# A change to a kernel

A Trainium2 kernel in Tile. Each change is traced through the code before it is run; then its result is given, and at the end why.

## The inputs

From the reference program:

~~~python
D_MODEL = 1024
BATCH = 1
SEQ = 1024
DEPTH = 1
FOX_HEADS = 8
FOX_HEAD_DIM = 64
FOX_WIDTH = FOX_HEADS * FOX_HEAD_DIM
Q_BLOCK = 128
GLA_HEADS = 4
GLA_KEY_DIM = 64
GLA_VAL_DIM = 128
GLA_K_WIDTH = GLA_HEADS * GLA_KEY_DIM
GLA_V_WIDTH = GLA_HEADS * GLA_VAL_DIM
GLA_GATE_RANK = 16
GLA_TAU = 16.0
GLA_CHUNK = 64
POOL_WINDOWS = (2, 4, 8, 16)
POOL_GROUPS = len(POOL_WINDOWS)
POOL_GROUP_DIM = 128
POOL_WIDTH = POOL_GROUPS * POOL_GROUP_DIM
N_BRANCHES = 3
RMS_EPS = 1e-6
IN_SPLITS = (FOX_WIDTH, FOX_WIDTH, FOX_WIDTH, FOX_HEADS,
             GLA_K_WIDTH, GLA_K_WIDTH, GLA_V_WIDTH, GLA_GATE_RANK,
             POOL_WIDTH,
             FOX_WIDTH, GLA_V_WIDTH, POOL_WIDTH,
             N_BRANCHES * D_MODEL)
IN_WIDTH = sum(IN_SPLITS)
kernel_name = 'hybrid_fox_gla_pool_gated_block'
_drawn_inputs = setup_inputs
def setup_inputs(seed: int = 0) -> dict:
    key = jax.random.key(seed)
    ks = jax.random.split(key, 18)
    f32 = jnp.float32
    def nrm(k, shape, std):
        return jax.random.normal(k, shape, f32) * std
    return {
        'x': nrm(ks[0], (BATCH, SEQ, D_MODEL), 1.0),
        'c': nrm(ks[1], (BATCH, D_MODEL), 1.0),
        'w_ada': nrm(ks[2], (DEPTH, D_MODEL, 3 * D_MODEL), 0.5 * D_MODEL ** -0.5),
        'b_ada': nrm(ks[3], (DEPTH, 3 * D_MODEL), 0.01),
        'g_pre': 1.0 + nrm(ks[4], (DEPTH, D_MODEL), 0.1),
        'g_post': 1.0 + nrm(ks[5], (DEPTH, D_MODEL), 0.1),
        'w_in': nrm(ks[6], (DEPTH, D_MODEL, IN_WIDTH), D_MODEL ** -0.5),
        'b_forget': 2.0 + nrm(ks[7], (DEPTH, FOX_HEADS), 0.5),
        'w_gla_gate': nrm(ks[8], (DEPTH, GLA_GATE_RANK, GLA_K_WIDTH), GLA_GATE_RANK ** -0.5),
        'b_gla_gate': nrm(ks[9], (DEPTH, GLA_K_WIDTH), 0.1),
        'g_gla_norm': 1.0 + nrm(ks[10], (DEPTH, GLA_V_WIDTH), 0.1),
        'w_pool': nrm(ks[11], (DEPTH, POOL_GROUPS, POOL_GROUP_DIM, POOL_GROUP_DIM), POOL_GROUP_DIM ** -0.5),
        'pool_scale': 1.0 + nrm(ks[12], (DEPTH, POOL_WIDTH), 0.1),
        'w_br_fox': nrm(ks[13], (DEPTH, FOX_WIDTH, D_MODEL), FOX_WIDTH ** -0.5),
        'w_br_gla': nrm(ks[14], (DEPTH, GLA_V_WIDTH, D_MODEL), GLA_V_WIDTH ** -0.5),
        'w_br_pool': nrm(ks[15], (DEPTH, POOL_WIDTH, D_MODEL), POOL_WIDTH ** -0.5),
        'w_out': nrm(ks[16], (DEPTH, D_MODEL, D_MODEL), D_MODEL ** -0.5),
    }
def setup_inputs(seed=0):
    import zlib
    import numpy as np
    out = dict(_drawn_inputs(seed))
    spreads = {}
    factors = {'b_ada': 4.411, 'b_gla_gate': 5.77, 'g_gla_norm': 2.82, 'pool_scale': 3.156}
    for name, (base, spread) in spreads.items():
        noise = np.random.default_rng([zlib.crc32(name.encode()), seed]).standard_normal(out[name].shape)
        drawn = base * np.exp(spread * noise) if base else spread * noise
        out[name] = jnp.asarray(drawn.astype(out[name].dtype))
    for name, factor in factors.items():
        out[name] = (out[name] * factor).astype(out[name].dtype)
    return out
~~~

## The kernel

This version passes the check below. Parts that the changes do not touch are left out, as marked.

~~~python
from contextlib import ExitStack
import concourse.bass as bass
import concourse.tile as tile
from concourse import bass_utils, mybir
from concourse.masks import make_identity
from concourse._compat import with_exitstack
F32 = mybir.dt.float32
F32R = mybir.dt.float32r
U32 = mybir.dt.uint32
AF = mybir.ActivationFunctionType
ALU = mybir.AluOpType
AX = mybir.AxisListType
PSUM = bass.MemoryType.PSUM
P = 128
S = 1024
D = 1024
HALF = 512
NK = D // P
EPS = 1e-6
C_FQ, C_FK, C_FV, C_FF = 0, 512, 1024, 1536
C_GQ, C_GK, C_GV, C_LR = 1544, 1800, 2056, 2568
C_PU, C_ZF, C_ZG, C_ZP, C_M = 2584, 3096, 3608, 4120, 4632
@with_exitstack
def kernel_body(
# ... lines 25 to 27 left out
    c: bass.AP,
    w_ada: bass.AP,
    b_ada: bass.AP,
    g_pre: bass.AP,
# ... lines 32 to 44 left out
):
    nc = tc.nc
    V, A, G, T = nc.vector, nc.scalar, nc.gpsimd, nc.tensor
    def pool(name, bufs=1, side="left", space=None):
        kw = dict(name=name, bufs=bufs, reuse_waits="tile")
        if space is not None:
            kw["space"] = space
        else:
            kw["side"] = side
        return tc.tile_pool(**kw)
    def open_pool(name, **kw):
        stack = ExitStack()
        return stack.enter_context(pool(name, **kw)), stack
    def after(later, earlier):
        tc.add_manual_dep(later.ins, earlier.ins.name,
                          mybir.DependencyInfo(mybir.DependencyClass.NoSync, mybir.DependencyReason.DATA),
                          reason="issue order")
    def halves():
        return ((0, slice(0, HALF)), (1, slice(HALF, S)))
    cst = ctx.enter_context(pool("cst"))
    wp, wp_stack = open_pool("wp")
    ps_acc = ctx.enter_context(pool("ps_acc", bufs=2, space=PSUM))
    BANKS = {"a": 2, "b": 1, "c": 2, "d": 1}
    def bank(tag, name, shape=(P, HALF)):
        if tag == "acc":
            return ps_acc.tile(list(shape), F32, tag="acc", name=name, bufs=2)
        return ps_acc.tile(list(shape), F32, tag=tag, name=name, bufs=BANKS[tag])
    dram = ctx.enter_context(tc.tile_pool(name="dram", bufs=1, space=bass.MemoryType.DRAM))
    def spill(name, n):
        return [dram.tile([P, S], F32, tag=f"{name}{j}", name=f"{name}{j}") for j in range(n)]
# ... lines 75 to 80 left out
    fc_dram = dram.tile([8, S], F32, tag="fc_d", name="fc_d")
    v_dram = [dram.tile([S, 256], F32, tag=f"v_d{b}", name=f"v_d{b}") for b in range(2)]
    hp, hp_stack = open_pool("hp")
    def const(shape, name, dt=F32):
        return cst.tile(shape, dt, tag=name, name=name)
    def split(raw, hi, lo, scale=1.0, E=None):
        i = A.activation(hi, raw, AF.Copy, scale=scale)
        if scale == 1.0:
            j = (E or V).tensor_tensor(out=lo, in0=raw, in1=hi.bitcast(F32), op=ALU.subtract)
        else:
            j = V.scalar_tensor_tensor(
                out=lo, in0=raw, scalar=scale, in1=hi.bitcast(F32), op0=ALU.mult, op1=ALU.subtract
            )
        return i, j
    def wtile(tag, name, dt=F32R, shape=(P, NK, P)):
        return wp.tile(list(shape), dt, tag=tag, name=name, bufs=1 if tag == "wr" else 3)
    def load_w(src, name):
        raw = wtile("wr", f"wr_{name}", F32)
        nc.sync.dma_start(raw, src.rearrange("(k p) e -> p k e", p=P))
        hi, lo = wtile("wh", f"wh_{name}"), wtile("wl", f"wl_{name}")
        split(raw, hi, lo)
        return hi, lo
    def load_w_in(col, name):
        return load_w(w_in[0, :, col : col + P], name)
    def load_w_256(src, name):
        parts = []
        for kh in range(2):
            rows = src[kh * 512 : (kh + 1) * 512, :].rearrange("(k p) e -> p k e", p=P)
            raw = wtile("wr", f"wr_{name}{kh}", F32, (P, 4, 256))
            nc.sync.dma_start(raw, rows)
            hi, lo = (wtile(t, f"{t}_{name}{kh}", shape=(P, 4, 256)) for t in ("wh", "wl"))
            split(raw, hi, lo)
            parts.append((hi, lo))
        return parts
    def mm3(ps, wh, wl, rh, rl, first, last):
        T.matmul(ps, wh, rh, start=first, stop=False)
        T.matmul(ps, wh, rl, start=False, stop=False)
        T.matmul(ps, wl, rh, start=False, stop=last)
    hh, hl = [], []
    def proj_T(col, name, evac, tag_pool=None):
        wh, wl = load_w_in(col, name)
        for i, hs in halves():
            ps = ps_acc.tile([P, HALF], F32, tag="acc", name=f"ps_{name}{i}")
            for k in range(NK):
                mm3(ps, wh[:, k, :], wl[:, k, :], hh[k][:, hs], hl[k][:, hs], k == 0, k == NK - 1)
            with tc.high_priority():
                evac(i, hs, ps)
    def proj_N256(col, name, evac):
        parts = load_w_256(w_in[0, :, col : col + 256], name)
        for st in range(S // P):
            sl = slice(st * P, (st + 1) * P)
            ps = ps_acc.tile([P, 256], F32, tag="acc", name=f"ps_{name}{st}")
            for k in range(NK):
                wh, wl = parts[k // 4]
                wh, wl = wh[:, k % 4, :], wl[:, k % 4, :]
                T.matmul(ps, hh[k][:, sl], wh, start=(k == 0), stop=False)
                T.matmul(ps, hh[k][:, sl], wl, start=False, stop=False)
                T.matmul(ps, hl[k][:, sl], wh, start=False, stop=(k == NK - 1))
            with tc.high_priority():
                evac(st, ps)
    shr, shr_stack = open_pool("shr", side="right")
    XT = ["x0", "x1", "x2", "x3", "x4", "x5"]
    GT = ["g0", "g1", "g2", "g3"]
    def sh(tag, name, shape=(P, S), dt=F32):
        return shr.tile(list(shape), dt, tag=tag, name=name, bufs=3 if tag == "t" else 1)
    for tag in GT + XT + ["t"] * 3:
        sh(tag, f"{tag}_")
    gq, gk, cum = [None] * 2, [None] * 2, [None] * 2
    gla_c, gla_c_stack = open_pool("gla_c", side="right")
    gmask = gla_c.tile([P, 6, 64], F32, tag="gmask", name="gmask")
    sel4 = gla_c.tile([P, 4, P], F32R, tag="sel4", name="sel4")
    wg_sb = gla_c.tile([16, 256], F32, tag="wg_sb", name="wg_sb")
    ident = const([P, P], "ident")
    make_identity(nc, ident)
    c32 = const([P, 1], "c32")
    G.memset(c32, 1.0 / 32.0)
    one_col = const([P, 1], "one_col")
    V.memset(one_col, 1.0)
    colv = const([P, 64], "colv")
    b_f = const([64, 1], "b_f")
    V.memset(b_f, 0.0)
    sc = const([P, NK], "sc")
    modc = const([P, 3, NK], "modc")
    LV = [16, 8, 4, 2]
    G.memset(gmask, 1.0)
# ... lines 166 to 168 left out
        G.affine_select(out=m, in_=m, pattern=[[-2 * b, n], [0, b]], base=0, channel_multiplier=1,
                        compare_op=ALU.is_ge, fill=0.0)
        G.affine_select(out=m, in_=m, pattern=[[2 * b, n], [0, b]], base=b - 1, channel_multiplier=-1,
                        compare_op=ALU.is_ge, fill=0.0)
    for li, top in ((4, 1), (5, 0)):
        m = gmask[:, li, :]
        G.affine_select(out=m, in_=m, pattern=[[-2, 64]], base=0, channel_multiplier=1,
                        compare_op=ALU.is_ge, fill=0.0)
        G.affine_select(out=m, in_=m, pattern=[[2, 64]], base=top, channel_multiplier=-1,
                        compare_op=ALU.is_ge, fill=0.0)
    for h in range(4):
        V.tensor_copy(sel4[:, h, :], ident[:, 32 * h : 32 * h + 1].to_broadcast([P, P]))
    st_pool, st_stack = open_pool("start", side="right")
    vec = st_pool.tile([32, P], F32, tag="vec", name="vec")
    vec2 = st_pool.tile([10, P], F32, tag="vec2", name="vec2")
    def rows(eng, tile_, dst, n, src):
        eng.dma_start(tile_[dst : dst + n, :], src.rearrange("o (t p) -> (o t) p", p=P))
    rows(nc.scalar, vec, 0, 8, c)
    rows(nc.scalar, vec, 8, 16, b_ada[:, 0 : 2 * D])
    rows(nc.scalar, vec, 24, 8, g_pre)
    wa = []
    def load_wa(kt):
        parts = []
        for z in range(2):
            col = z * D + kt * P
            t = sh((GT + ["t"] * 3)[(2 * kt + z) % 7], f"wa{kt}{z}", (P, NK, P))
            nc.sync.dma_start(t, w_ada[0, :, col : col + P].rearrange("(k p) e -> p k e", p=P))
            parts.append(t)
        wa.append(parts)
    xn = [st_pool.tile([P, D], F32, tag=f"xn{st}", name=f"xn{st}") for st in range(8)]
    def load_x(st):
        nc.sync.dma_start(xn[st], x[0, st * P : (st + 1) * P, :])
    for st in range(4):
        load_x(st)
    load_wa(0)
    for st in range(4, 8):
        load_x(st)
    xT = [hp.tile([P, S], F32, tag=(f"hl{k + 1}" if k < 7 else "hh7"), name=f"xT{k}") for k in range(NK)]
    ss = st_pool.tile([P, 8], F32, tag="ss", name="ss")
    def norm_x(hf):
        hs = slice(hf * HALF, (hf + 1) * HALF)
        sl = slice(4 * hf, 4 * hf + 4)
        for st in range(4 * hf, 4 * hf + 4):
            junk = hp.tile([P, D], F32, tag=f"hh{5 + st % 2}", name=f"junk{st}")
            if st % 2 == 0:
                A.activation(junk, xn[st], AF.Square, accum_out=ss[:, st : st + 1])
            else:
                V.tensor_tensor_reduce(out=junk, in0=xn[st], in1=xn[st], scale=1.0, scalar=0.0,
                                       op0=ALU.mult, op1=ALU.add, accum_out=ss[:, st : st + 1])
        V.tensor_scalar(out=ss[:, sl], in0=ss[:, sl], scalar1=1.0 / D, scalar2=EPS, op0=ALU.mult, op1=ALU.add)
        A.activation(ss[:, sl], ss[:, sl], AF.Sqrt)
        V.reciprocal(ss[:, sl], ss[:, sl])
        pR = bank("da"[hf], f"pR{hf}", (P, 4, P))
        for j in range(4):
            T.matmul(pR[:, j, :], ss[:, 4 * hf + j : 4 * hf + j + 1].to_broadcast([P, P]), ident, start=True, stop=True)
        A.copy(rT[:, hs], pR.rearrange("p a b -> p (a b)"))
    def transpose_x(hf, k0, k1):
        hs = slice(hf * HALF, (hf + 1) * HALF)
        for kt in range(k0, k1):
            px = bank((("a", "a", "c", "c"), ("c", "c", "acc", "acc"))[hf][kt % 4], f"px{kt}{hf}")
            for j in range(4):
                T.transpose(px[:, j * P : (j + 1) * P], xn[4 * hf + j][:, kt * P : (kt + 1) * P], ident)
            if kt % 2 == 0:
                A.copy(xT[kt][:, hs], px)
            else:
                V.tensor_copy(xT[kt][:, hs], px)
    def start_w(col, name, tags):
        raw = wtile(("wh", "wl")[name == "gk0"], f"wr_{name}", F32)
        nc.sync.dma_start(raw, w_in[0, :, col : col + P].rearrange("(k p) e -> p k e", p=P))
        hi = sh(tags[0], f"wh_{name}", (P, NK, P), F32R)
        lo = sh(tags[1], f"wl_{name}", (P, NK, P), F32R)
        return raw, hi, lo
    def split_w(w, k0, k1):
        raw, hi, lo = w
        split(raw[:, k0:k1, :], hi[:, k0:k1, :], lo[:, k0:k1, :])
    def modulation(kt):
        if kt > 0 and kt + 2 < NK:
            load_wa(kt + 2)
        pr = bank("b", f"pr{kt}", (P, 2, P))
        for z in range(2):
            for k in range(NK):
                j = k % 4
                T.matmul(pr[32 * j : 32 * j + 32, z, :], sc[:, k : k + 1].to_broadcast([P, 32]), wa[kt][z][:, k, :],
                         start=(k < 4), stop=(k >= 4))
        ar = st_pool.tile([P, 2, P], F32, tag="ar", name=f"ar{kt}", bufs=2)
        A.copy(ar, pr)
        pt = bank("d", f"pt{kt}", (P, 2, P))
        for j in range(2):
            T.transpose(pt[:, j, :], ar[:, j, :], ident)
        mc = st_pool.tile([P, 2], F32, tag="mc", name=f"mc{kt}", bufs=2)
        V.tensor_reduce(mc, pt.rearrange("p a (g r) -> p a g r", r=32)[:, :, :, 0], axis=AX.X, op=ALU.add)
        V.tensor_tensor(out=modc[:, 0, kt : kt + 1], in0=mc[:, 0:1], in1=bsh[:, kt : kt + 1], op=ALU.add)
        V.tensor_tensor(out=mc[:, 1:2], in0=mc[:, 1:2], in1=bsc[:, kt : kt + 1], op=ALU.add)
        V.scalar_tensor_tensor(out=modc[:, 1, kt : kt + 1], in0=mc[:, 1:2], scalar=1.0,
                               in1=gpre[:, kt : kt + 1], op0=ALU.add, op1=ALU.mult)
    def modulate(kt):
        hh.append(hp.tile([P, S], F32R, tag=f"hh{kt}", name=f"hh{kt}"))
        hl.append(hp.tile([P, S], F32R, tag=f"hl{kt}", name=f"hl{kt}"))
        for hf, hs in halves():
            E = V if kt < 2 else G
            E.tensor_tensor(out=xT[kt][:, hs], in0=xT[kt][:, hs], in1=rT[:, hs], op=ALU.mult)
            ht = st_pool.tile([P, HALF], F32, tag="ht", name=f"ht{kt}{hf}", bufs=3)
            V.tensor_scalar(out=ht, in0=xT[kt][:, hs], scalar1=modc[:, 1, kt : kt + 1],
                            scalar2=modc[:, 0, kt : kt + 1], op0=ALU.mult, op1=ALU.add)
            split(ht, hh[kt][:, hs], hl[kt][:, hs])
    transpose_x(0, 0, NK)
    rT = st_pool.tile([P, S], F32, tag="xn0", name="rT")
    pc = bank("d", "pc", (P, 32))
    T.transpose(pc, vec, ident[0:32, 0:32])
    V.tensor_copy(colv[:, 0:32], pc)
    cv, bsh, bsc, gpre = colv[:, 0:8], colv[:, 8:16], colv[:, 16:24], colv[:, 24:32]
    th8 = st_pool.tile([P, 8], F32, tag="th8", name="th8")
    A.activation(th8, cv, AF.Tanh, scale=0.5)
    sc8 = st_pool.tile([P, 8], F32, tag="sc8", name="sc8")
    V.scalar_tensor_tensor(out=sc8, in0=th8, scalar=1.0, in1=cv, op0=ALU.add, op1=ALU.mult)
    V.tensor_scalar(out=sc, in0=sc8, scalar1=0.5, scalar2=None, op0=ALU.mult)
    norm_x(0)
    modulation(0)
    norm_x(1)
    transpose_x(1, 0, 2)
    wn = st_pool.tile([P, NK, 64], F32, tag="wn", name="wn")
    V.memset(wn, 0.0)
    nc.sync.dma_start(wn[:, :, 0:16], w_in[0, :, C_LR : C_LR + 16].rearrange("(k p) e -> p k e", p=P))
    nc.sync.dma_start(wn[:, :, 32:40], w_in[0, :, C_FF : C_FF + 8].rearrange("(k p) e -> p k e", p=P))
    wnr = st_pool.tile([P, NK, P], F32R, tag="wnr", name="wnr")
    split(wn[:, 0:2, :], wnr[:, 0:2, 0:64], wnr[:, 0:2, 64:128])
    wq = start_w(C_GQ, "gq0", ("x3", "x4"))
    wk = start_w(C_GK, "gk0", ("x5", "x2"))
    nc.sync.dma_start(b_f[32:40, :], b_forget.rearrange("o e -> e o"))
    rows(nc.sync, vec2, 0, 4, g_gla_norm)
    rows(nc.sync, vec2, 4, 4, pool_scale)
    rows(nc.sync, vec2, 8, 2, b_gla_gate)
    nc.sync.dma_start(wg_sb, w_gla_gate[0])
    load_wa(1)
    load_wa(2)
    modulate(0)
    split_w(wq, 0, 2)
    split_w(wk, 0, 2)
    transpose_x(1, 2, 4)
    modulation(1)
    ps_q = [bank("acc", f"ps_gq0{i}") for i in range(2)]
    ps_n = [bank("a", f"ps_n{i}") for i in range(2)]
    ps_k = [bank("c", f"ps_gk0{i}") for i in range(2)]
    pc2 = bank("d", "pc2", (P, 10))
    T.transpose(pc2, vec2, ident[0:10, 0:10])
    V.tensor_copy(colv[:, 32:42], pc2)
    ggn, psc, bgate = colv[:, 32:36], colv[:, 36:40], colv[:, 40:42]
    def first_products(kt):
        f, l = kt == 0, kt == NK - 1
        for i, hs in halves():
            if f:
                T.matmul(ps_n[i], wnr[:, kt, :], hh[kt][:, hs], start=True, stop=False)
            T.matmul(ps_n[i][0:64, :], wnr[:, kt, 0:64], hl[kt][:, hs], start=False, stop=False)
            if not f:
                T.matmul(ps_n[i], wnr[:, kt, :], hh[kt][:, hs], start=False, stop=l)
        for (_, wh, wl), pss in ((wq, ps_q), (wk, ps_k)):
            for i, hs in halves():
                mm3(pss[i], wh[:, kt, :], wl[:, kt, :], hh[kt][:, hs], hl[kt][:, hs], f, l)
    transpose_x(1, 4, NK)
    for kt in range(NK):
        if kt == 0:
            modulate(1)
            split(wn[:, 2:NK, :], wnr[:, 2:NK, 0:64], wnr[:, 2:NK, 64:128])
        if kt % 2 == 0 and kt + 2 < NK:
            split_w(wq, kt + 2, kt + 4)
            split_w(wk, kt + 2, kt + 4)
        if kt + 2 < NK:
            modulation(kt + 2)
        if 0 < kt < NK - 1:
            modulate(kt + 1)
        first_products(kt)
    SCL = 0.125
    def evac_q(p):
        return lambda i, hs, ps: A.activation(gq[p][:, hs], ps, AF.Copy, scale=SCL)
    def evac_k(p):
        return lambda i, hs, ps: A.copy(gk[p][:, hs], ps)
    for p in range(2):
        gq[p], gk[p], cum[p] = (sh(XT[3 * p + n], f"{nm}{p}") for n, nm in enumerate(("gq", "gk", "cum")))
    lrf = sh("t", "lrf", (64, S))
    lrT = lrf[0:16, :]
    ffx = lrf
    for i, hs in halves():
        evac_q(0)(i, hs, ps_q[i])
        evac_k(0)(i, hs, ps_k[i])
        nt = st_pool.tile([64, HALF], F32, tag="nt", name=f"nt{i}", bufs=2)
        A.copy(nt, ps_n[i][64:128, :])
        V.tensor_tensor(out=lrT[:, hs], in0=ps_n[i][0:16, :], in1=nt[0:16, :], op=ALU.add)
        V.scalar_tensor_tensor(out=ffx[32:40, hs], in0=ps_n[i][32:40, :], scalar=b_f[32:40, :], in1=nt[32:40, :],
                               op0=ALU.add, op1=ALU.add)
    def log_sigmoid(xt, n, name, tag):
        w = xt.shape[-1]
        e = sh(tag[0], f"{name}e", (P, w))[n, :]
        a = sh(tag[1], f"{name}a", (P, w))[n, :]
        l = sh(tag[2], f"{name}l", (P, w))[n, :]
        V.scalar_tensor_tensor(out=e, in0=xt, scalar=-1.0, in1=xt, op0=ALU.mult, op1=ALU.min)
        A.activation(e, e, AF.Exp)
        A.activation(l, e, AF.Ln, bias=1.0)
        V.tensor_scalar(out=a, in0=e, scalar1=1.0, scalar2=-1.0, op0=ALU.add, op1=ALU.add)
        V.tensor_tensor(out=a, in0=a, in1=e, op=ALU.subtract)
        V.scalar_tensor_tensor(out=l, in0=xt, scalar=0.0, in1=l, op0=ALU.min, op1=ALU.subtract)
        V.tensor_tensor(out=l, in0=l, in1=a, op=ALU.add)
        return l
    st_stack.close()
    ogla = [None] * 4
    gt_, gt_stack = open_pool("gla_tail", side="right")
    gp, gp_stack = open_pool("gla", side="right")
    def forget_logs():
        r8 = slice(32, 40)
        lf = log_sigmoid(ffx[r8, :], r8, "lf", GT[0:3])
        fcum = sh(GT[3], "fcum", (64, S))
        V.tensor_tensor_scan(out=fcum[r8, :], data0=one_col[r8, :].to_broadcast([8, S]), data1=lf, initial=0.0,
                             op0=ALU.mult, op1=ALU.add)
        nc.sync.dma_start(fc_dram, fcum[r8, :])
    vg = [[None] * 8 for _ in range(2)]
    def evac_vg(b):
        def f(st, ps):
            t = gp.tile([P, 256], F32, tag="vg", name=f"vg{b}{st}", bufs=10)
            A.copy(t, ps)
            vg[b][st] = t
        return f
    def evac_vf(b):
        def f(st, ps):
            t = gp.tile([P, 256], F32, tag="vf", name=f"vf{b}{st}", bufs=3)
            A.copy(t, ps)
            nc.sync.dma_start(v_dram[b][st * P : (st + 1) * P, :], t)
        return f
    msq = [gt_.tile([P, HALF], F32, tag=f"msq{p}", name=f"msq{p}") for p in range(2)]
    def gates(p):
        xt = sh(GT[3], f"lx{p}")
        for i, hs in halves():
            ps = bank("b", f"psl{p}{i}")
            T.matmul(ps, wg_sb[:, p * P : (p + 1) * P], lrT[:, hs], start=True, stop=True)
            A.activation(xt[:, hs], ps, AF.Identity, bias=bgate[:, p : p + 1])
        l = log_sigmoid(xt, slice(0, P), f"gl{p}", GT[0:3])
        V.tensor_scalar(out=l, in0=l, scalar1=1.0 / 16.0, scalar2=None, op0=ALU.mult)
        for cc in range(8):
            cs = slice(cc * P, (cc + 1) * P)
            V.tensor_tensor_scan(out=cum[p][:, cs], data0=one_col.to_broadcast([P, P]), data1=l[:, cs], initial=0.0,
                                 op0=ALU.mult, op1=ALU.add)
    qbd = []
    for i in range(3):
        t = gp.tile([P, 4, 2, 64], F32, tag=f"qbd{i}", name=f"qbd{i}")
        G.memset(t, 0.0)
        qbd.append(t)
    scs = []
    for i in range(2):
        t = gp.tile([P, 4, P], F32, tag=f"scs{i}", name=f"scs{i}")
        G.memset(t, 0.0)
        scs.append(t)
    qrot = [0]
    srot = [0]
    state = [None, None]
    def level_ops(p, hs, b, uid):
        n = HALF // (2 * b)
        cv4 = cum[p][:, hs].rearrange("p (n t b) -> p n t b", t=2, b=b)
        q4 = gq[p][:, hs].rearrange("p (n t b) -> p n t b", t=2, b=b)
        ref = cv4[:, :, 0, b - 1 : b].to_broadcast([P, n, b])
        e = gp.tile([P, n, 2, b], F32, tag="e", name=f"e{uid}", bufs=2)
        G.tensor_tensor(out=e[:, :, 0, :], in0=ref, in1=cv4[:, :, 0, :], op=ALU.subtract)
        G.tensor_tensor(out=e[:, :, 1, :], in0=cv4[:, :, 1, :], in1=ref, op=ALU.subtract)
        A.activation(e, e, AF.Exp)
        kt_ = gp.tile([P, HALF], F32, tag="kt_", name=f"kt{uid}", bufs=2)
        V.tensor_tensor(out=kt_, in0=gk[p][:, hs], in1=e.rearrange("p n t b -> p (n t b)"), op=ALU.mult)
        qb = next_qbd()
        for h in range(2):
            r = slice(64 * h, 64 * h + 64)
            if b <= 64:
                nb = 64 // b
# ... lines 437 to 443 left out
    def next_qbd():
        t = qbd[qrot[0] % 3]
        qrot[0] += 1
        return t
    def last_ops(p, hs, uid):
# ... lines 449 to 451 left out
        e = gp.tile([P, HALF // 2], F32, tag="e", name=f"eo{uid}", bufs=2)
        V.tensor_tensor(out=e, in0=cv2[:, :, 1], in1=cv2[:, :, 0], op=ALU.subtract)
        A.activation(e, e, AF.Exp)
        kt_ = gp.tile([P, HALF // 2, 2], F32, tag="kt_", name=f"ko{uid}", bufs=2)
        V.tensor_tensor(out=kt_[:, :, 0], in0=k2[:, :, 0], in1=e, op=ALU.mult)
        A.copy(kt_[:, :, 1], k2[:, :, 1])
        res = []
        for par in (1, 0):
            qb = next_qbd()
            for h in range(2):
                r = slice(64 * h, 64 * h + 64)
                V.tensor_copy(qb[r, :, h, :], q2[r, :, par].rearrange("p (c n) -> p c n", n=64))
            res.append(qb)
        return kt_.rearrange("p n t -> p (n t)"), res[0], gk[p][:, hs], res[1]
    mark = []
    def gla_unit(p, hf):
        hs = slice(hf * HALF, (hf + 1) * HALF)
        uid = f"{p}{hf}"
        cum3 = cum[p][:, hs].rearrange("p (c t) -> p c t", t=P)
        ec = gp.tile([P, HALF], F32, tag="e", name=f"ec{uid}", bufs=2)
        A.activation(ec, cum[p][:, hs], AF.Exp)
        qe = gp.tile([P, HALF], F32, tag="qe", name=f"qe{uid}", bufs=2)
        V.tensor_tensor(out=qe, in0=gq[p][:, hs], in1=ec, op=ALU.mult)
        el = gp.tile([P, 4], F32, tag="el", name=f"el{uid}", bufs=2)
        V.tensor_copy(el, ec.rearrange("p (c t) -> p c t", t=P)[:, :, P - 1])
        ek = gp.tile([P, HALF], F32, tag="e", name=f"ek{uid}", bufs=2)
        V.tensor_tensor(out=ek.rearrange("p (c t) -> p c t", t=P),
                        in0=cum3[:, :, P - 1 : P].to_broadcast([P, 4, P]), in1=cum3, op=ALU.subtract)
        A.activation(ek, ek, AF.Exp)
        kh = gp.tile([P, HALF], F32, tag="kh", name=f"kh{uid}")
        V.tensor_tensor(out=kh, in0=gk[p][:, hs], in1=ek, op=ALU.mult)
        sc = [scs[0], scs[1]]
        def put(cp, lv, mi, ps):
            dst = sc[cp]
            if lv == 64:
                A.copy(dst[0:64, :, 64:128], ps[0:64])
            elif lv == 32:
                A.copy(dst[0:32, :, 32:64], ps[0:32, :, 0:32])
                A.copy(dst[64:96, :, 96:128], ps[64:96, :, 32:64])
            elif lv >= 2:
                n = 64 // lv
                d = dst.rearrange("p c (n t b) -> p c n t b", t=2, b=lv)[:, :, :, 1, :]
                m = gmask[:, mi, :].rearrange("p (n b) -> p n b", b=lv).unsqueeze(1).to_broadcast([P, 4, n, lv])
                V.copy_predicated(d, m.bitcast(U32), ps.rearrange("p c (n b) -> p c n b", b=lv))
            else:
                d = dst.rearrange("p c (n t) -> p c n t", t=2)[:, :, :, 1 if lv == 1 else 0]
                m = gmask[:, mi, :].unsqueeze(1).to_broadcast([P, 4, 64])
                V.copy_predicated(d, m.bitcast(U32), ps)
        def emit(lv_list):
            for cp in range(2):
                pl = bank("a", f"psc{uid}{lv_list[0][0]}{cp}", (P, 4, len(lv_list), 64))
                for li, (lv, mi, kt_, qb) in enumerate(lv_list):
                    for c2 in range(2):
                        cc = cp * 2 + c2
                        T.matmul(pl[:, 2 * c2 : 2 * c2 + 2, li, :], kt_[:, cc * P : (cc + 1) * P], qb[:, cc],
                                 start=True, stop=True)
                for li, (lv, mi, kt_, qb) in enumerate(lv_list):
                    put(cp, lv, mi, pl[:, :, li, :])
        lvls = [64, 32, 16, 8, 4, 2]
        mis = [None, None, 0, 1, 2, 3]
        for a in range(0, 6, 2):
            lst = []
            for j in (a, a + 1):
                kt_, qb = level_ops(p, hs, lvls[j], f"{uid}_{lvls[j]}")
                lst.append((lvls[j], mis[j], kt_, qb))
            emit(lst)
        k1, q1, k0, q0 = last_ops(p, hs, uid)
        emit([(1, 4, k1, q1), (0, 5, k0, q0)])
        ops_ = [bank("c", f"pso{uid}{h}") for h in range(2)]
        for cc in range(4):
            ch = hf * 4 + cc
            ts_ = slice(cc * P, (cc + 1) * P)
            vt = vg[p][ch]
            for h in range(2):
                T.matmul(ops_[h][:, ts_], vt[:, h * P : (h + 1) * P], sc[cc // 2][:, (cc % 2) * 2 + h, :],
                         start=True, stop=(ch == 0))
            for h in range(2):
                if ch > 0:
                    r = slice(64 * h, 64 * h + 64)
                    T.matmul(ops_[h][:, ts_], state[p][r, :], qe[r, ts_], start=False, stop=True)
            if ch < 7:
                pk = bank("b", f"pk{uid}{cc}", (P, P))
                T.transpose(pk, kh[:, ts_], ident)
                kn = gp.tile([P, P], F32, tag="kn", name=f"kn{uid}{cc}", bufs=2)
                A.copy(kn, pk)
                pd = bank("d", f"pd{uid}{cc}", (P, P))
                for h in range(2):
                    T.matmul(pd[64 * h : 64 * h + 64, :], kn[:, 64 * h : 64 * h + 64], vt[:, h * P : (h + 1) * P],
                             start=True, stop=True)
                sn = gp.tile([P, P], F32, tag="S", name=f"S{uid}{cc}", bufs=3)
                if ch == 0:
                    V.tensor_copy(sn, pd)
                else:
                    i = V.scalar_tensor_tensor(out=sn, in0=state[p], scalar=el[:, cc : cc + 1], in1=pd,
                                           op0=ALU.mult, op1=ALU.add)
                state[p] = sn
                if (p, hf, cc) == (0, 0, 2):
                    mark.append(i)
        pm = bank("d", f"pm{uid}")
        o2s = []
        for h in range(2):
            hd = 2 * p + h
            if hf == 0:
                ogla[hd] = gt_.tile([P, S], F32, tag="ogla", name=f"ogla{hd}", bufs=2)
            A.activation(ogla[hd][:, hs], ops_[h], AF.Copy, scale=ggn[:, hd : hd + 1])
            o2 = gp.tile([P, HALF], F32, tag="o2", name=f"o2{uid}{h}", bufs=2)
            A.activation(o2, ops_[h], AF.Square)
            o2s.append(o2)
        for h in range(2):
            r = 32 * (2 * hf + h)
            T.matmul(pm[r : r + 32, :], c32.to_broadcast([P, 32]), o2s[h], start=True, stop=True)
        r = slice(64 * hf, 64 * hf + 64)
        V.tensor_scalar(out=msq[p][r, :], in0=pm[r, :], scalar1=32.0 / P, scalar2=EPS, op0=ALU.mult, op1=ALU.add)
    last = []
    def rms_gla(p):
        A.activation(msq[p], msq[p], AF.Sqrt)
        last.append(V.reciprocal(msq[p], msq[p]))
        rr = sh(GT[0], f"rr{p}", dt=F32R)
        rh, rl = rr[:, 0:HALF], rr[:, HALF:S]
        split(msq[p], rh, rl)
        for h in range(2):
            hd = 2 * p + h
            for hf, hs in halves():
                pb = bank("c", f"pb{hd}{hf}")
                T.matmul(pb, sel4[:, 2 * hf + h, :], rh, start=True, stop=False)
                T.matmul(pb, sel4[:, 2 * hf + h, :], rl, start=False, stop=True)
                V.tensor_tensor(out=ogla[hd][:, hs], in0=ogla[hd][:, hs], in1=pb, op=ALU.mult)
# ... lines 579 to 597 left out
    NH = NK // 2
    LO, HI = slice(0, HALF), slice(HALF, S)
# ... lines 600 to 602 left out
    TQ = {"T2": tq, "T3": tq, "T4": tr}
    for nm in ("T3", "T2", "T4"):
        for k in range(NH):
            for part in "hl":
                TQ[nm].tile([P, HALF], F32R, tag=f"{nm}{part}{k}", name=f"{nm}{part}{k}_")
    def small(tag, name, bufs=2, dt=F32):
        bufs = SB.get(tag, bufs)
        return sp.tile([P, HALF], dt, tag=tag, name=name, bufs=bufs)
    T1, T2, T3, T4 = [], [], [], []
    wrot = [0]
    def wt(name, dt=F32R):
        wrot[0] += 1
        return sh((["t"] * 3 + XT)[(wrot[0] - 1) % 9], name, dt=dt)
    def h_combos():
        late = []
        for k in range(NH):
# ... lines 619 to 628 left out
            for lst, src, nm in ((T2, b22, "T2"), (T3, b12, "T3"), (T4, b21, "T4")):
                hi = TQ[nm].tile([P, HALF], F32R, tag=f"{nm}h{k}", name=f"{nm}h{k}")
                lo = TQ[nm].tile([P, HALF], F32R, tag=f"{nm}l{k}", name=f"{nm}l{k}")
# ... lines 632 to 634 left out
        for k in range(NH):
            split(late[k], hh[k][:, HI], hl[k][:, HI])
            T1.append((hh[k][:, HI], hl[k][:, HI]))
    def load_seven(col, name):
        raw = []
        for kh in range(2):
            t = wtile(("wr", "wh")[kh], f"wr_{name}{kh}", F32, (P, NH, 256))
# ... lines 642 to 646 left out
        def st(n, in0, in1, op):
            t = tmp[(n - 1) // 2][:, (LO, HI)[(n - 1) % 2]].rearrange("p (k e) -> p k e", k=NH)
            G.tensor_tensor(out=t, in0=in0, in1=in1, op=op)
            return t
# ... lines 651 to 662 left out
    SB = {"p1": 1}
    def seven(col, name, dst, post):
        ws = load_seven(col, name)
        o = [dst(0), dst(1)]
        def prod(n, rhs):
            ps = bank(("acc", "a", "c", "a", "c", "b", "d")[n], f"pp{n}_{name}")
            hi, lo = ws[n]
            for k in range(NH):
                rh, rl = rhs(k)
                mm3(ps, hi[:, k, :], lo[:, k, :], rh, rl, k == 0, k == NH - 1)
            return ps
        def plus(E, dst, a, b):
            with tc.high_priority():
                E.tensor_tensor(out=dst, in0=a, in1=b, op=ALU.add)
        def out_(E, j, i, a, b):
            hs = (LO, HI)[i]
            plus(E, o[j][:, hs], a, b)
            post(j, i, hs)
# ... lines 681 to 703 left out
        out_(V, 1, 0, ps, u2)
    def plain(col, name, dst, post):
        for j in range(2):
            o = dst(j)
            def ev(i, hs, ps):
                A.copy(o[:, hs], ps)
                post(j, i, hs)
            proj_T(col + j * P, f"{name}{j}", ev)
    def pair(col, name, f, fin, fn=None):
        o, done = {}, {}
        def dst(j):
            o[j] = big(f"o{j}_{name}") if f is plain else small_out(j, name)
            return o[j]
        def post(j, i, hs):
            if fn is not None:
                with tc.high_priority():
                    fn(o[j][:, hs], f"{name}{j}{i}")
            done[j] = done.get(j, 0) + 1
            if done[j] == 2:
                fin(j, o[j])
# ... lines 724 to 726 left out
    def to_dram(tiles):
        return lambda j, t: stores.append(nc.sync.dma_start(tiles[j], t))
    brot = [0]
    def big(name, dt=F32):
        brot[0] += 1
        return sh(GT[brot[0] % 2], name, dt=dt)
    def parts_to_dram(t, hi_d, lo_d, name, scale=1.0, hi=None):
        if hi is None:
            hi = big(f"hi_{name}", F32R)
        split(t, hi, t.bitcast(F32R), scale)
        nc.sync.dma_start(hi_d, hi.bitcast(F32))
        nc.sync.dma_start(lo_d, t)
    def fin_qk(q, hd_, ld_, scale, name):
        return lambda j, t: parts_to_dram(t, hd_[2 * q + j], ld_[2 * q + j], f"{name}{q}{j}", scale)
    def og_parts(h):
        g, t = big(f"og_in{h}"), big(f"szg{h}")
        nc.sync.dma_start(g, og_dram[h])
        nc.sync.dma_start(t, szg_dram[h])
        G.tensor_tensor(out=t, in0=t, in1=g, op=ALU.mult)
        parts_to_dram(t, ogh_dram[h], ogl_dram[h], f"og{h}", hi=g.bitcast(F32R))
    def small_out(j, name):
        return wtile(("wh", "wl")[j], f"o{j}_{name}", F32, (P, S))
    def silu2(t, name):
        th = small("v", f"th{name}")
        A.activation(th, t, AF.Tanh, scale=0.5)
        V.scalar_tensor_tensor(out=t, in0=th, scalar=1.0, in1=t, op0=ALU.add, op1=ALU.mult)
    def tanh_m(t, name):
        A.activation(t, t, AF.Tanh, scale=0.5)
# ... lines 755 to 759 left out
        cur, sh = u, 1
# ... lines 761 to 766 left out
        V.tensor_tensor(out=cur[:, 0 : w - 1], in0=cur[:, 0 : w - 1], in1=rc[:, 0 : w - 1], op=ALU.mult)
        V.tensor_tensor(out=u[:, 0 : w - 1], in0=cur[:, 0 : w - 1], in1=u[:, 0 : w - 1], op=ALU.subtract)
        V.scalar_tensor_tensor(out=u[:, w - 1 : S], in0=cur[:, w - 1 : S], scalar=1.0 / w, in1=u[:, w - 1 : S],
                               op0=ALU.mult, op1=ALU.subtract)
    def fin_pool(q, d):
        def f(j, t):
            g = 2 * q + j
            raw = sp.tile([P, P], F32, tag="wpr", name=f"wpr{g}")
            nc.sync.dma_start(raw, w_pool[0, g])
            wph = sp.tile([P, P], F32R, tag="wph", name=f"wph{g}")
            wpl = sp.tile([P, P], F32R, tag="wpl", name=f"wpl{g}")
# ... lines 778 to 805 left out
    def load_kl(p, h):
        r3 = (2 * p + h) % 3
        t = sh(GT[0], f"kl{p}{h}", dt=F32R) if r3 == 0 else fq_.tile([P, S], F32R, tag=f"kl{r3}", name=f"kl{p}{h}")
        for rows_ in (slice(0, 64), slice(64, 128)):
            nc.sync.dma_start(t[rows_, :].bitcast(F32), fkl_dram[p][64 * h : 64 * h + 64, :])
        kl[p, h] = t
# ... lines 812 to 828 left out
    def chunks(W):
        if W <= HALF:
            return [(0, W)]
        return [(0, HALF), (HALF, W)]
    ahead = {}
    def scores(p, h, i):
        uid = f"{p}{h}{i}"
        W = (i + 1) * P
        q_t = hq[p, h][:, i * P : (i + 1) * P]
        fd = cst.tile([P, P], F32, tag="Fd", name=f"Fd{uid}", bufs=2)
        G.affine_select(out=fd, in_=Fb[p, h][:, i * P : W], pattern=[[-1, P]], base=0,
                        channel_multiplier=1, compare_op=ALU.is_ge, fill=1e30)
        if trot[0] % 6 < 3:
            t = sh("t", f"t{uid}")
        else:
            t = fp.tile([P, S], F32, tag="t2", name=f"t{uid}", bufs=3)
        trot[0] += 1
        mx = cst.tile([P, 4], F32, tag="mx", name=f"mx{uid}", bufs=3)
# ... lines 847 to 864 left out
        ng = cst.tile([P, 1], F32, tag="ng", name=f"ng{uid}", bufs=3)
        V.tensor_reduce(ng, mx[:, 0:nm], axis=AX.X, op=ALU.max, negate=True)
        sm = cst.tile([P, 1], F32, tag="sm", name=f"sm{uid}", bufs=3)
        A.activation(t[:, :W], t[:, :W], AF.Exp, bias=ng[:, 0:1], accum_out=sm)
        V.reciprocal(sm, sm)
        V.tensor_scalar(out=t[:, :W], in0=t[:, :W], scalar1=sm[:, 0:1], scalar2=None, op0=ALU.mult)
        return t
    def start_ahead():
        load_kl(0, 0)
        load_qk(0)
        for i in (7, 6):
            ahead[0, 0, i] = scores(0, 0, i)
# ... lines 877 to 891 left out
    def load_y(src, name):
        raw = yp.tile([P, NK, P], F32, tag="wr", name=f"wr_{name}", bufs=2)
        nc.sync.dma_start(raw[:, 0:4, :], src.rearrange("(k p) e -> p k e", p=P))
        hi = yp.tile([P, 4, P], F32R, tag="wh", name=f"wh_{name}", bufs=2)
        lo = yp.tile([P, 4, P], F32R, tag="wl", name=f"wl_{name}", bufs=2)
        split(raw[:, 0:4, :], hi, lo, 0.25)
        return hi, lo
# ... lines 899 to 901 left out
    def load_v(b):
        for kh in (1, 0):
            t = fq_.tile([P, 4, 256], F32, tag="vf", name=f"vf{b}{kh}", bufs=3)
            nc.sync.dma_start(t, v_dram[b][kh * HALF : (kh + 1) * HALF, :].rearrange("(k p) e -> p k e", p=P))
            vf[b, kh] = t
    def attention(p):
        ofox[p] = fp.tile([P, S], F32, tag="ofox", name=f"ofox{p}", bufs=2)
        for g in range(3, -1, -1):
            nkb = 2 * g + 2
            pts = {}
            for h in range(2):
                for kg in range((nkb + 3) // 4):
                    pts[h, kg] = fp.tile([P, 4, 256], F32, tag="PT", name=f"PT{p}{g}{h}{kg}", bufs=4)
# ... lines 915 to 936 left out
        z = yp.tile([P, S], F32, tag="z", name=f"szf{p}")
# ... lines 938 to 941 left out
        G.tensor_tensor(out=z, in0=o, in1=z, op=ALU.mult)
# ... lines 943 to 946 left out
        G.tensor_tensor(out=z.bitcast(F32R), in0=z, in1=o, op=ALU.subtract)
        nc.sync.dma_start(ofh_dram[p], o)
        nc.sync.dma_start(ofl_dram[p], z)
    def ld(name, src):
        t = yp.tile([P, S], F32, tag="ld", name=name, bufs=2)
        if src is not None:
            nc.sync.dma_start(t, src)
        return t
# ... lines 955 to 959 left out
    def og_tiles(b, k):
        pl = oga if b else ogf
        oh = pl.tile([P, S], F32R, tag="ogh", name=f"ogh{b}{k}", bufs=4)
        ol = pl.tile([P, S], F32R, tag="ogl", name=f"ogl{b}{k}", bufs=4)
        og[b][k] = (oh, ol)
        return oh, ol
    def og_load(b, k):
        oh, ol = og_tiles(b, k)
        nc.sync.dma_start(oh.bitcast(F32), og_hi[b][k])
        return nc.sync.dma_start(ol.bitcast(F32), og_lo[b][k])
    pre = {}
    def y_tile(b, j, mode, banks=("acc", "acc")):
        wbr = (w_br_fox, w_br_gla, w_br_pool)[b]
        wh, wl = pre.pop((b, j)) if (b, j) in pre else load_y(wbr[0, :, j * P : (j + 1) * P], f"y{b}{j}")
        t = ld(f"m_in{b}{j}", m_dram[b * 8 + j])
        if mode == "first":
            merged[j] = mA.tile([P, S], F32, tag="mA", name=f"mrg{j}", bufs=8)
        if mode == "last":
            mh[j] = mA.tile([P, S], F32R, tag="mA", name=f"mh{j}", bufs=8)
            ml[j] = mB.tile([P, S], F32R, tag="mB", name=f"ml{j}", bufs=8)
        for i, hs in halves():
# ... lines 981 to 989 left out
            else:
                E = G if j < 7 else V
                E.tensor_tensor(out=t[:, hs], in0=t[:, hs], in1=merged[j][:, hs], op=ALU.add)
                split(t[:, hs], mh[j][:, hs], ml[j][:, hs])
    gb = yp.tile([P, D], F32, tag="gb", name="gb")
    stores.append(nc.sync.dma_start(gb, b_ada[0:1, 2 * D : 3 * D].to_broadcast([P, D])))
    def gate_part(q):
        raw = yp.tile([P, NK, P], F32, tag="wr", name=f"wrg{q}", bufs=2)
        nc.sync.dma_start(raw, w_ada[0, :, 2 * D + q * P : 2 * D + (q + 1) * P].rearrange("(k p) e -> p k e", p=P))
        ps = ps_acc.tile([P, HALF], F32, tag="acc", name=f"psg{q}")
# ... lines 1000 to 1002 left out
        gr = yp.tile([P, P], F32, tag="gr", name=f"gr{q}", bufs=2)
        A.copy(gr, ps[:, 0:P])
        pg = ps_acc.tile([P, HALF], F32, tag="acc", name=f"pg{q}")
        T.matmul(pg[:, 0:P], c32.to_broadcast([P, P]), gr, start=True, stop=True)
        qs = slice(q * P, (q + 1) * P)
        V.tensor_tensor(out=gb[:, qs], in0=pg[:, 0:P], in1=gb[:, qs], op=ALU.add)
# ... lines 1009 to 1027 left out
    KEEP = 3
# ... lines 1029 to 1043 left out
    def load_wo(k2, n):
        raw = yp.tile([P, 2, HALF], F32, tag="wr", name=f"wro{k2}{n}", bufs=2)
        nc.sync.dma_start(raw, w_out[0, k2 * 256 : (k2 + 1) * 256, n * HALF : (n + 1) * HALF].rearrange(
            "(k p) e -> p k e", p=P))
        hi = wo.tile([P, 2, HALF], F32R, tag=f"woh{k2}{n}", name=f"woh{k2}{n}")
        lo = wo.tile([P, 2, HALF], F32R, tag=f"wol{k2}{n}", name=f"wol{k2}{n}")
        split(raw, hi, lo)
        woh.append(hi)
        wol.append(lo)
# ... lines 1053 to 1057 left out
    V.tensor_tensor(out=gb, in0=gb, in1=gpo, op=ALU.mult)
    for st in range(8):
        sl = slice(st * P, (st + 1) * P)
        xr = ld(f"xr{st}", x[0, sl, :])
        y = ogf.tile([P, D], F32, tag="ogh", name=f"yo{st}", bufs=4)
        jk = ogf.tile([P, D], F32, tag="ogl", name=f"jk{st}", bufs=4)
        s2 = yp.tile([P, 4], F32, tag="s2", name=f"s2{st}", bufs=2)
# ... lines 1065 to 1076 left out
        r = yp.tile([P, 1], F32, tag="r", name=f"r{st}", bufs=2)
        V.tensor_reduce(r, s2[:, 0 : len(cuts) - 1], axis=AX.X, op=ALU.add)
        V.tensor_scalar(out=r, in0=r, scalar1=1.0 / D, scalar2=EPS, op0=ALU.mult, op1=ALU.add)
# ... lines 1080 to 1091 left out
_INS = ['x', 'c', 'w_ada', 'b_ada', 'g_pre', 'g_post', 'w_in', 'b_forget', 'w_gla_gate', 'b_gla_gate',
        'g_gla_norm', 'w_pool', 'pool_scale', 'w_br_fox', 'w_br_gla', 'w_br_pool', 'w_out']
_OUTS = [((1, 1024, 1024), 'float32')]
def kernel(**inputs):
# ... lines 1096 to 1102 left out
    for name in _INS:
        a = _np.ascontiguousarray(inputs[name])
        arrays[f"in_{name}_dram"] = a
        args.append(nc.dram_tensor(f"in_{name}_dram", a.shape, _mybir.dt.from_np(a.dtype), kind="ExternalInput").ap())
    for i, (shape, dtype) in enumerate(_OUTS):
        dt = _mybir.dt.from_np(_np.dtype(dtype))
        args.append(nc.dram_tensor(f"out_{i}_dram", shape, dt, kind="ExternalOutput").ap())
# ... lines 1110 to 1115 left out
~~~

## The check

Each version is built for the chip and then run in the instruction-level simulator with its race detector on. The run must end, and the outputs must be finite and agree with the reference within bounds. A version can fail by a data race, a semaphore race, a deadlock, NaN or inf, wrong values, a read of memory that it has not written, or a refusal by the build. The simulator fills memory that was never written with NaN and refuses most reads of bytes that still belong to an earlier tile. Tile gives a tile its slot at its first write; tiles of one tag take their slots in the order in which the code first writes them, while other ready work may be reordered; a deadlock over slots is found when the kernel is built. The race detector takes semaphore waits and drains, with what follows from them, as order. Queue order serves between TensorE's matmuls and transposes, except in the row-tile case below; on another engine it does not order a compute instruction's write after an earlier compute instruction's read, whatever the distance. It also counts as data races, when nothing orders them, two engines on one PSUM bank and 32-partition quadrant, reads included; two matmuls from different row tiles of one tiling mode into one bank and quadrant; and two Pool instructions in which different Q7 cores both read or both write the same 16 partitions, the cores being counted from each operand's start partition. A wait on an engine's compute instruction covers its earlier compute instructions. Most reads of SBUF or PSUM bytes last written under another tensor's name are refused, padding included.

## Change 1, to the kernel above

~~~diff
--- before.py
+++ after.py
@@ -187,28 +187,27 @@
     rows(nc.scalar, vec, 8, 16, b_ada[:, 0 : 2 * D])
     rows(nc.scalar, vec, 24, 8, g_pre)
     wa = []
-    def load_wa(kt):
-        parts = []
-        for z in range(2):
-            col = z * D + kt * P
-            t = sh((GT + ["t"] * 3)[(2 * kt + z) % 7], f"wa{kt}{z}", (P, NK, P))
-            nc.sync.dma_start(t, w_ada[0, :, col : col + P].rearrange("(k p) e -> p k e", p=P))
-            parts.append(t)
+    ring = [0]
+    def load_wa(j):
+        parts = {}
+        for kh in range(2):
+            for z in range(2):
+                t = sh((GT + ["t"] * 3 + XT[0:2])[ring[0] % 9], f"wa{j}{z}{kh}", (P, 4, 256))
+                ring[0] += 1
+                col = z * D + j * 256
+                nc.sync.dma_start(t, w_ada[0, kh * 512 : (kh + 1) * 512, col : col + 256].rearrange(
+                    "(k p) e -> p k e", p=P))
+                parts[z, kh] = t
         wa.append(parts)
     xn = [st_pool.tile([P, D], F32, tag=f"xn{st}", name=f"xn{st}") for st in range(8)]
-    def load_x(st):
+    for st in range(8):
         nc.sync.dma_start(xn[st], x[0, st * P : (st + 1) * P, :])
-    for st in range(4):
-        load_x(st)
     load_wa(0)
-    for st in range(4, 8):
-        load_x(st)
     xT = [hp.tile([P, S], F32, tag=(f"hl{k + 1}" if k < 7 else "hh7"), name=f"xT{k}") for k in range(NK)]
     ss = st_pool.tile([P, 8], F32, tag="ss", name="ss")
-    def norm_x(hf):
-        hs = slice(hf * HALF, (hf + 1) * HALF)
-        sl = slice(4 * hf, 4 * hf + 4)
-        for st in range(4 * hf, 4 * hf + 4):
+    def norm_x(g):
+        sl = slice(2 * g, 2 * g + 2)
+        for st in (2 * g, 2 * g + 1):
             junk = hp.tile([P, D], F32, tag=f"hh{5 + st % 2}", name=f"junk{st}")
             if st % 2 == 0:
                 A.activation(junk, xn[st], AF.Square, accum_out=ss[:, st : st + 1])
@@ -218,10 +217,9 @@
         V.tensor_scalar(out=ss[:, sl], in0=ss[:, sl], scalar1=1.0 / D, scalar2=EPS, op0=ALU.mult, op1=ALU.add)
         A.activation(ss[:, sl], ss[:, sl], AF.Sqrt)
         V.reciprocal(ss[:, sl], ss[:, sl])
-        pR = bank("da"[hf], f"pR{hf}", (P, 4, P))
-        for j in range(4):
-            T.matmul(pR[:, j, :], ss[:, 4 * hf + j : 4 * hf + j + 1].to_broadcast([P, P]), ident, start=True, stop=True)
-        A.copy(rT[:, hs], pR.rearrange("p a b -> p (a b)"))
+        a, b = 2 * g, 2 * g + 1
+        A.activation(xn[a], xn[a], AF.Copy, scale=ss[:, a : a + 1])
+        V.tensor_scalar(out=xn[b], in0=xn[b], scalar1=ss[:, b : b + 1], scalar2=None, op0=ALU.mult)
     def transpose_x(hf, k0, k1):
         hs = slice(hf * HALF, (hf + 1) * HALF)
         for kt in range(k0, k1):
@@ -241,38 +239,32 @@
     def split_w(w, k0, k1):
         raw, hi, lo = w
         split(raw[:, k0:k1, :], hi[:, k0:k1, :], lo[:, k0:k1, :])
-    def modulation(kt):
-        if kt > 0 and kt + 2 < NK:
-            load_wa(kt + 2)
-        pr = bank("b", f"pr{kt}", (P, 2, P))
-        for z in range(2):
-            for k in range(NK):
-                j = k % 4
-                T.matmul(pr[32 * j : 32 * j + 32, z, :], sc[:, k : k + 1].to_broadcast([P, 32]), wa[kt][z][:, k, :],
-                         start=(k < 4), stop=(k >= 4))
-        ar = st_pool.tile([P, 2, P], F32, tag="ar", name=f"ar{kt}", bufs=2)
-        A.copy(ar, pr)
-        pt = bank("d", f"pt{kt}", (P, 2, P))
-        for j in range(2):
-            T.transpose(pt[:, j, :], ar[:, j, :], ident)
-        mc = st_pool.tile([P, 2], F32, tag="mc", name=f"mc{kt}", bufs=2)
-        V.tensor_reduce(mc, pt.rearrange("p a (g r) -> p a g r", r=32)[:, :, :, 0], axis=AX.X, op=ALU.add)
-        V.tensor_tensor(out=modc[:, 0, kt : kt + 1], in0=mc[:, 0:1], in1=bsh[:, kt : kt + 1], op=ALU.add)
-        V.tensor_tensor(out=mc[:, 1:2], in0=mc[:, 1:2], in1=bsc[:, kt : kt + 1], op=ALU.add)
-        V.scalar_tensor_tensor(out=modc[:, 1, kt : kt + 1], in0=mc[:, 1:2], scalar=1.0,
-                               in1=gpre[:, kt : kt + 1], op0=ALU.add, op1=ALU.mult)
+    def modulation(j):
+        pr = bank("b", f"pr{j}", (P, 2, 256))
+        for kh in range(2):
+            for z in range(2):
+                for k in range(4):
+                    T.matmul(pr[32 * k : 32 * k + 32, z, :], sc[:, 4 * kh + k : 4 * kh + k + 1].to_broadcast([P, 32]),
+                             wa[j][z, kh][:, k, :], start=(kh == 0), stop=(kh == 1))
+        ar = st_pool.tile([P, 4, P], F32, tag="ar", name=f"ar{j}", bufs=2)
+        A.copy(ar, pr.rearrange("p z (c e) -> p (z c) e", e=P))
+        if j == 1:
+            load_wa(3)
+        pt = bank("d", f"pt{j}", (P, 4))
+        for i in range(4):
+            T.matmul(pt[:, i : i + 1], ar[:, i, :], c32, start=True, stop=True)
+        js = slice(2 * j, 2 * j + 2)
+        mc = st_pool.tile([P, 2], F32, tag="mc", name=f"mc{j}", bufs=2)
+        V.tensor_tensor(out=modc[:, 0, js], in0=pt[:, 0:2], in1=bsh[:, js], op=ALU.add)
+        V.tensor_tensor(out=mc, in0=pt[:, 2:4], in1=bsc[:, js], op=ALU.add)
+        V.tensor_tensor(out=modc[:, 1, js], in0=mc, in1=gpre[:, js], op=ALU.mult)
     def modulate(kt):
         hh.append(hp.tile([P, S], F32R, tag=f"hh{kt}", name=f"hh{kt}"))
         hl.append(hp.tile([P, S], F32R, tag=f"hl{kt}", name=f"hl{kt}"))
         for hf, hs in halves():
-            E = V if kt < 2 else G
-            E.tensor_tensor(out=xT[kt][:, hs], in0=xT[kt][:, hs], in1=rT[:, hs], op=ALU.mult)
-            ht = st_pool.tile([P, HALF], F32, tag="ht", name=f"ht{kt}{hf}", bufs=3)
-            V.tensor_scalar(out=ht, in0=xT[kt][:, hs], scalar1=modc[:, 1, kt : kt + 1],
+            V.tensor_scalar(out=xT[kt][:, hs], in0=xT[kt][:, hs], scalar1=modc[:, 1, kt : kt + 1],
                             scalar2=modc[:, 0, kt : kt + 1], op0=ALU.mult, op1=ALU.add)
-            split(ht, hh[kt][:, hs], hl[kt][:, hs])
-    transpose_x(0, 0, NK)
-    rT = st_pool.tile([P, S], F32, tag="xn0", name="rT")
+            split(xT[kt][:, hs], hh[kt][:, hs], hl[kt][:, hs])
     pc = bank("d", "pc", (P, 32))
     T.transpose(pc, vec, ident[0:32, 0:32])
     V.tensor_copy(colv[:, 0:32], pc)
@@ -282,9 +274,13 @@
     sc8 = st_pool.tile([P, 8], F32, tag="sc8", name="sc8")
     V.scalar_tensor_tensor(out=sc8, in0=th8, scalar=1.0, in1=cv, op0=ALU.add, op1=ALU.mult)
     V.tensor_scalar(out=sc, in0=sc8, scalar1=0.5, scalar2=None, op0=ALU.mult)
-    norm_x(0)
+    V.tensor_scalar(out=bsc, in0=bsc, scalar1=1.0, scalar2=None, op0=ALU.add)
+    for g in range(2):
+        norm_x(g)
+    transpose_x(0, 0, NK)
+    for g in range(2, 4):
+        norm_x(g)
     modulation(0)
-    norm_x(1)
     transpose_x(1, 0, 2)
     wn = st_pool.tile([P, NK, 64], F32, tag="wn", name="wn")
     V.memset(wn, 0.0)
@@ -304,8 +300,7 @@
     modulate(0)
     split_w(wq, 0, 2)
     split_w(wk, 0, 2)
-    transpose_x(1, 2, 4)
-    modulation(1)
+    transpose_x(1, 2, NK)
     ps_q = [bank("acc", f"ps_gq0{i}") for i in range(2)]
     ps_n = [bank("a", f"ps_n{i}") for i in range(2)]
     ps_k = [bank("c", f"ps_gk0{i}") for i in range(2)]
@@ -316,25 +311,19 @@
     def first_products(kt):
         f, l = kt == 0, kt == NK - 1
         for i, hs in halves():
-            if f:
-                T.matmul(ps_n[i], wnr[:, kt, :], hh[kt][:, hs], start=True, stop=False)
-            T.matmul(ps_n[i][0:64, :], wnr[:, kt, 0:64], hl[kt][:, hs], start=False, stop=False)
-            if not f:
-                T.matmul(ps_n[i], wnr[:, kt, :], hh[kt][:, hs], start=False, stop=l)
+            T.matmul(ps_n[i], wnr[:, kt, :], hh[kt][:, hs], start=f, stop=False)
+            T.matmul(ps_n[i], wnr[:, kt, :], hl[kt][:, hs], start=False, stop=l)
         for (_, wh, wl), pss in ((wq, ps_q), (wk, ps_k)):
             for i, hs in halves():
                 mm3(pss[i], wh[:, kt, :], wl[:, kt, :], hh[kt][:, hs], hl[kt][:, hs], f, l)
-    transpose_x(1, 4, NK)
     for kt in range(NK):
         if kt == 0:
-            modulate(1)
             split(wn[:, 2:NK, :], wnr[:, 2:NK, 0:64], wnr[:, 2:NK, 64:128])
         if kt % 2 == 0 and kt + 2 < NK:
             split_w(wq, kt + 2, kt + 4)
             split_w(wk, kt + 2, kt + 4)
-        if kt + 2 < NK:
-            modulation(kt + 2)
-        if 0 < kt < NK - 1:
+            modulation(kt // 2 + 1)
+        if kt + 1 < NK:
             modulate(kt + 1)
         first_products(kt)
     SCL = 0.125
~~~

### Trace

1. The diff, hunk by hunk.
   - `load_wa(j)`: four tiles `(P, 4, 256)` per call on a ring of nine slots, g0-g3, three `t`, x0, x1. All eight x loads now precede `load_wa(0)`.
   - `norm_x(g)`: groups of two row tiles; the `pR`/`rT` broadcast goes, and `xn` is scaled in place.
   - `modulation(j)`: four calls replace eight; `pr` `(P, 2, 256)` on tag b, `ar` `[P, 4, P]`, `pt` `(P, 4)` on tag d by products with `c32`, `modc` two columns at a time, `load_wa(3)` inside j == 1.
   - `modulate`: `rT` product and `ht` removed; `xT[kt]` is updated in place and split directly into `hh[kt]`, `hl[kt]`.
   - Start sequence: `bsc` gains 1 in place; `norm_x(0)`, `norm_x(1)`, `transpose_x(0)`, `norm_x(2)`, `norm_x(3)`, `modulation(0)`.
   - `transpose_x(1, 2, NK)` in one call, and `modulation(1)` moves into the loop.
   - `first_products`: full 128-column products with both `hh` and `hl`; the loop calls `modulation(kt // 2 + 1)` and `modulate(kt + 1)`.

2. Ring. A tile is 4*256 fp32 = 4 KiB, the size of `(P, S)`. Calls: j=0 takes g0-g3; j=1 takes t, t, t, x0; j=2 takes x1, g0, g1, g2; j=3 takes g3, t, t, t. Is any slot retaken before its reader is written in the code? `load_wa(2)` follows `modulation(0)`, the reader of wa0. `load_wa(3)` sits after all the matmuls of `modulation(1)`, the readers of wa1, and g3's reader was `modulation(0)`. x0 and x1 are next taken by `gq0` and `gk0` after the loop, when `modulation(1)` and `modulation(2)` are traced. `start_w` uses x3, x4, x5, x2 only. Each reuse has its readers earlier, so the ring closes.

3. `norm_x`. g=0 handles st 0, 1; g=3 handles 6, 7. The junk tags alternate hh5, hh6. The square sums read `xn` before the in-place scale, and Tile tracks that write-after-read. `transpose_x(0)` reads `xn[0..3]` after groups 0 and 1; `transpose_x(1)` reads `xn[4..7]` after groups 2 and 3. The scale per row is 1/rms in `ss`, so `xT` arrives already normalised and the `rT` product is not missed.

4. `modulation`, values. `wa[j][z, kh][:, k, :]` holds rows kh*512 + k*128 on, and the stationary column is `sc[:, 4*kh + k]`: matching chunks. `pt` contracts 128 partitions, 32 copies of each of four partial sums, with 1/32: right. Columns i=0,1 are z=0, and i=2,3 are z=1, matching `pt[:, 0:2]` and `pt[:, 2:4]`. `bsc` has its 1 added before use. Matmul width 256, bank exactly 2 KiB.

5. `modulation`, written bits. For quadrant k the order is (kh0,z0) start, (kh0,z1) start, (kh1,z0), (kh1,z1). Does the second start touch the first group? The Trainium skill's PSUM page states that a `first_mm` matmul clears the bits of the whole 2 KiB bank over the quadrants it writes. z=0 and z=1 share one bank and quadrant k. So (kh0,z1) clears the bits of the z=0 columns, and (kh1,z0) with `start=False` overwrites rather than adds. The shift row loses chunks 0-3 of the sum; the scale row (z=1) is whole. The old loop finished z=0 before z=1 started. On a chip, in issue order, this gives finite wrong values: half of the shift's terms are gone, far beyond rounding.

6. `modulate`, slots. `xT[k]` sits on tag `hl{k+1}` for k<7, and `xT[7]` on `hh7`. `hp` is opened with `bufs` at its default 1, and no override is given.
   - kt=0: `hl0` has no earlier owner; `hh0` likewise. Reads `xT[0]` on hl1. Fine.
   - kt=3: `hl[3]` takes the slot of `xT[2]`, whose last access is in `modulate(2)`, already traced. `hh3` is free. Reads `xT[3]` on hl4.
   - kt=5: `hh5` held junk, long finished; `hl5` held `xT[4]`, finished in `modulate(4)`.
   - kt=7: `hl[7]` takes the slot of `xT[6]`, finished. `hh[7]` takes the slot of `xT[7]`.

7. kt=7 in detail. `split(xT[kt][:, hs], hh[kt][:, hs], hl[kt][:, hs])` begins with `i = A.activation(hi, raw, AF.Copy, scale=scale)`: it reads `xT[7]` and makes the first write to `hh[7]`. That write needs slot hh7, held by `xT[7]` until its release, and the release depends on all accessors of `xT[7]`. One of these accessors is the activation itself; others are the subtraction after it, with `in0=raw`, and the whole second half. Can reordering free it, as it might earlier? Formerly `split` read `ht`, a separate tile with three buffers, so both halves could reach `ht`, release `xT[7]`, and only then write `hh[7]`. With `ht` gone the activation waits for its own completion. No order of instructions satisfies that.

8. Could hh7 have another slot? `hh.append(hp.tile([P, S], F32R, tag=f"hh{kt}", name=f"hh{kt}"))` gives a distinct tile under the same tag with one buffer, not a view of `xT[7]`. The cycle stands.

9. Remaining places. `modc`: `modulate(1)` needs columns 0-1 from `modulation(0)`; `modulate(2)` at kt=1 follows `modulation(1)` at kt=0; `modulate(6)` at kt=5 follows `modulation(3)` at kt=4. At kt=6 the guard `kt + 2 < NK` is false, so no fifth call. `ps_n`: start only on kt=0's first product, then accumulation into all 128 rows; rows 64-127 gain only the small low-by-low term, which `nt` adds in. Tag d's `pt` is read on VectorE from PSUM, with one PSUM input per instruction.

10. Weighing. Two faults are found. The overwritten shift sum (step 5) needs a run to appear. The slot cycle on hh7 (step 7) is certain on every schedule and is met when the kernel is built, so it comes first. The forecast is a deadlock over the hh7 slot at build time.

Verdict before the run: it deadlocks (chance of passing: 2 in 100).

### Result

The version deadlocked.

~~~text
DeadlockException: Deadlock detected!
Tile hh7_718 (needed by I-721, InstActivation from kernel.py::87) is waiting for a slot of tag 'hh7' (without tag= or offset=, a tile's tag is its name) of pool 'hp' (bufs=1); all of that tag's slots are held by xT7_240.
Tile wr_fv00_1578 (needed by I-1579, InstDMACopy from kernel.py::110) is waiting for a slot of tag 'wr' of pool 'wp' (bufs=1); all of that tag's slots are held by wr_gk1_1299.
Tile wh_gk1_1301 (needed by I-1303, InstActivation from kernel.py::87) is waiting for a slot of tag 'wh' of pool 'wp' (bufs=3); all of that tag's slots are held by wh_gq1_1243, wh_gv00_824, wh_gv01_830.
Tile ps_gv00_834 (needed by I-835, InstMatmult from kernel.py::136) is waiting for a slot of tag 'acc' of pool 'ps_acc' (bufs=2); all of that tag's slots are held by ps_gq00_459, ps_gq01_460.
If the tiles on a line above must be live at the same time, raise bufs= for their tag or give some of them another tag.
  line 1099, in kernel: with _tile.TileContext(nc, schedule_with_timeline_sim=True) as tc:
~~~

## Trying a fix

Step 7 found this: hh7_718, needed by the activation at line 87, waits for the single hh7 slot held by xT7_240, its own input; the wp and acc lines are likely downstream. The repair rehouses xT[7] in xn0 and finishes each z group, curing step 5's cleared bits.

~~~diff
--- before.py
+++ after.py
@@ -204,5 +204,6 @@
         nc.sync.dma_start(xn[st], x[0, st * P : (st + 1) * P, :])
     load_wa(0)
-    xT = [hp.tile([P, S], F32, tag=(f"hl{k + 1}" if k < 7 else "hh7"), name=f"xT{k}") for k in range(NK)]
+    xT = [(hp if k < 7 else st_pool).tile([P, S], F32, tag=(f"hl{k + 1}" if k < 7 else "xn0"), name=f"xT{k}")
+          for k in range(NK)]
     ss = st_pool.tile([P, 8], F32, tag="ss", name="ss")
     def norm_x(g):
@@ -242,6 +243,6 @@
     def modulation(j):
         pr = bank("b", f"pr{j}", (P, 2, 256))
-        for kh in range(2):
-            for z in range(2):
+        for z in range(2):
+            for kh in range(2):
                 for k in range(4):
                     T.matmul(pr[32 * k : 32 * k + 32, z, :], sc[:, 4 * kh + k : 4 * kh + k + 1].to_broadcast([P, 32]),
~~~

The first write to xT[7] follows every transpose that reads xn[0], so xn0 is free then, as it was for rT, and no space is added. hh7 then has one owner. With z outermost, each sum ends before the next start clears the bits of its quadrant. The remaining risk is a later fault in left-out lines, since hp now meets the hh7 tag later and its layout may shift. Chance of passing: 86 in 100.

The patched version passed the check.

The run confirms that `xT[7]` can live in `xn0`: the build ends and the check passes, though the patched version was not run on a chip. The patch cures the slot cycle and keeps the in-place update and the products with `c32` that replaced the transposes of `ar`. It gives up the kh-outermost order of the products in `modulation`, and a free slot for the first write to `xT[7]`, which now waits for all readers of `xn[0]`. The z-outermost hunk had no run of its own, so the run does not prove that it was needed.

## Why change 1 failed

A tile takes its slot at its first write, by the check's own rule, and a slot with one buffer is free only when every access to its holder is done. So a tile's first write must not read the slot's holder. The kernel before the change had the same tag for `xT[7]`, but `ht`, with `bufs=3`, stood between the reads of `xT[7]` and the split, so both halves could be read out first.

On a chip. The build stops while the instructions are being ordered, so no program exists and nothing reaches a chip.

The trace in hindsight. The forecast was right, and step 7 decided it: the activation "reads `xT[7]` and makes the first write to `hh[7]`". Step 6 rightly clears the `hl` tags. Step 5's second fault, the z = 1 start clearing the z = 0 bits, was never run: the build stopped first, and the patched version has the loops turned, with z outside kh. The runs leave step 5 unsettled, and it rests on the PSUM rule that it cites. No deciding step rested on left-out lines.

To carry over. When a change drops a temporary and works in place, check whether another tile's first write must take the slot of the in-place tile while that write reads it, or while a later access to it needs that write: the write then waits for itself. With more buffers the same holds once every slot of the tag is held in this way.
